# A change to a kernel

A Trainium2 kernel in raw Bass. Each change is traced through the code before it is run; then its result is given, and at the end why.

## The inputs

From the reference program:

~~~python
D_MODEL = 1024
BATCH = 1
SEQ = 512
DEPTH = 2
DEC_BATCH = 8
DEC_SEQ = 4
PAST_LEN = 2048
PAGE_SIZE = 128
N_META = 16
N_ATTN = (DEPTH + 1) // 2
N_SSM = DEPTH // 2
WINDOW = 128
BLOCK = WINDOW
HEAD_DIM = 128
ATTN_WIDTH = 2 * D_MODEL
N_HEADS = ATTN_WIDTH // HEAD_DIM
N_KV_HEADS = 4
GQA_GROUP = N_HEADS // N_KV_HEADS
ATTN_PROJ = ATTN_WIDTH + 2 * N_KV_HEADS * HEAD_DIM + ATTN_WIDTH
D_INNER = 2 * D_MODEL
SSM_HEAD_DIM = 64
SSM_HEADS = D_INNER // SSM_HEAD_DIM
D_STATE = 128
SSM_GROUPS = 4
CONV_W = 4
CONV_DIM = D_INNER + 2 * SSM_GROUPS * D_STATE
SSM_PROJ = D_INNER + CONV_DIM + SSM_HEADS
SSM_CHUNK = 128
EPS = 1e-6
kernel_name = "swa_sink_mamba2_interleaved_step"
_drawn_inputs = setup_inputs
def setup_inputs(seed: int = 0) -> dict:
    key = jax.random.key(seed)
    ks = jax.random.split(key, 24)
    f32 = jnp.float32
    w_buf = min(WINDOW, PAST_LEN)
    nrm = lambda k, shape, s=1.0: jax.random.normal(k, shape, f32) * s
    dt0 = jnp.exp(jax.random.uniform(ks[15], (N_SSM, SSM_HEADS), f32) * (math.log(0.1) - math.log(0.001)) + math.log(0.001))
    return {
        "x_prompt": nrm(ks[0], (BATCH, SEQ, D_MODEL)),
        "x_sample": nrm(ks[1], (DEC_BATCH, DEC_SEQ, D_MODEL)),
        "cache_k": nrm(ks[2], (N_ATTN, DEC_BATCH, w_buf, N_KV_HEADS, HEAD_DIM)),
        "cache_v": nrm(ks[3], (N_ATTN, DEC_BATCH, w_buf, N_KV_HEADS, HEAD_DIM)),
        "state_conv": nrm(ks[4], (N_SSM, DEC_BATCH, CONV_W - 1, CONV_DIM)),
        "state_ssm": nrm(ks[5], (N_SSM, DEC_BATCH, SSM_HEADS, SSM_HEAD_DIM, D_STATE), 0.1),
        "meta_tokens": nrm(ks[6], (N_META, D_MODEL)),
        "norm_w": 1.0 + nrm(ks[7], (DEPTH, D_MODEL), 0.02),
        "w_attn_in": nrm(ks[8], (N_ATTN, D_MODEL, ATTN_PROJ), D_MODEL ** -0.5),
        "q_norm_w": 1.0 + nrm(ks[9], (N_ATTN, HEAD_DIM), 0.02),
        "k_norm_w": 1.0 + nrm(ks[10], (N_ATTN, HEAD_DIM), 0.02),
        "attn_sinks": nrm(ks[11], (N_ATTN, N_HEADS), 0.5),
        "w_attn_out": nrm(ks[12], (N_ATTN, ATTN_WIDTH, D_MODEL), ATTN_WIDTH ** -0.5),
        "w_ssm_in": nrm(ks[13], (N_SSM, D_MODEL, SSM_PROJ), D_MODEL ** -0.5),
        "conv_w": nrm(ks[14], (N_SSM, CONV_W, CONV_DIM), CONV_W ** -0.5),
        "conv_b": nrm(ks[16], (N_SSM, CONV_DIM), 0.01),
        "dt_bias": dt0 + jnp.log(-jnp.expm1(-dt0)),
        "a_log": jnp.log(jax.random.uniform(ks[17], (N_SSM, SSM_HEADS), f32, 1.0, 16.0)),
        "d_skip": 1.0 + nrm(ks[18], (N_SSM, SSM_HEADS), 0.02),
        "ssm_norm_w": 1.0 + nrm(ks[19], (N_SSM, D_INNER), 0.02),
        "w_ssm_out": nrm(ks[20], (N_SSM, D_INNER, D_MODEL), D_INNER ** -0.5),
    }
def setup_inputs(seed=0):
    import zlib
    import numpy as np
    out = dict(_drawn_inputs(seed))
    spreads = {}
    factors = {'q_norm_w': 8.0,
     'attn_sinks': 64.0,
     'conv_b': 3.328,
     'd_skip': 15.302,
     'ssm_norm_w': 12.419}
    for name, (base, spread) in spreads.items():
        noise = np.random.default_rng([zlib.crc32(name.encode()), seed]).standard_normal(out[name].shape)
        drawn = base * np.exp(spread * noise) if base else spread * noise
        out[name] = __import__('jax').numpy.asarray(drawn.astype(out[name].dtype))
    for name, factor in factors.items():
        out[name] = (out[name] * factor).astype(out[name].dtype)
    return out
~~~

## The kernel

This version passes the check below. Parts that the changes do not touch are left out, as marked.

~~~python
from contextlib import ExitStack
import numpy as np
import concourse.bass as bass
from concourse import mybir
F32 = mybir.dt.float32
F32R = mybir.dt.float32r
ACT = mybir.ActivationFunctionType
ALU = mybir.AluOpType
P = 128
D_MODEL, SEQ, N_META, DEC_B, DEC_S = 1024, 512, 16, 8, 4
PROMPT = N_META + SEQ
SAMPLE = DEC_B * DEC_S
T = PROMPT + SAMPLE
HALF = T // 2
GROUPS = 4
HEADS = 4
WIDTH = HEADS * P
SSM_H = 8
KM = D_MODEL // P
XBC = 2048 + 2 * WIDTH
EPS = 1e-6
COL = [0, 16, 144, 272, 400, 528]
LEN = [16, 128, 128, 128, 128, 32]
ORDER = [5, 0, 1, 2, 3, 4]
UNITS = len(ORDER)
STAGES = 2 * GROUPS
HALO = 3
SEG = HALO + DEC_S
CONV_IN = HALO + PROMPT + DEC_B * SEG
CONV_OUT = CONV_IN - HALO
# ... lines 31 to 37 stand in the diff
SQUARE_ORDER = [1, 2, 3, 4, 0, 5]
STACK = 3 * SAMPLE
C_ID, C_MASK, C_CAUS, C_SMASK, C_LAST, C_BTOK, C_BEND, C_SUM4, C_RESET, C_SATT = np.cumsum(
    [0, 128, 256, 128, 32, 32, 8, 8, SAMPLE, T]).tolist()
C_END = C_SATT + DEC_B * P + SAMPLE
NEG = -1e30
def shape_constants():
# ... lines 45 to 48 left out
    c[:, C_MASK:C_MASK + 2 * P] = np.where((k > i) & (k <= i + P), 0, NEG)
# ... lines 50 to 63 left out
    c[:, C_SATT:C_SATT + DEC_B * P] = np.where((q // DEC_S == n // P) & (n % P > q % DEC_S), 0, NEG)
    m = np.arange(SAMPLE)[None, :]
    c[:, C_SATT + DEC_B * P:] = np.where((q // DEC_S == m // DEC_S) & (m % DEC_S <= q % DEC_S), 0, NEG)
# ... lines 67 to 81 left out
def plan():
    slabs, halves = [], []
    def add(kind, stage, count, tiles_per_slab):
        for i in range(count):
            slabs.append((kind, stage, i))
            if kind == "out" and stage >= GROUPS - 1:
                continue
            for t in range(tiles_per_slab * i, tiles_per_slab * (i + 1)):
                for half in range(2):
                    halves.append((kind, stage, t, half))
# ... lines 92 to 109 left out
def build(nc, x_prompt, x_sample, cache_k, cache_v, state_conv, state_ssm, meta_tokens, norm_w,
          w_attn_in, q_norm_w, k_norm_w, attn_sinks, w_attn_out, w_ssm_in, conv_w, conv_b, dt_bias,
          a_log, d_skip, ssm_norm_w, w_ssm_out, consts, y_prompt, y_sample, k_prompt, v_prompt,
          conv_prompt, ssm_prompt, k_sample, v_sample, conv_sample, ssm_sample, a_scratch):
    slabs, halves = plan()
    slab_no = {key: n for n, key in enumerate(slabs)}
# ... lines 116 to 124 left out
    def slab_source(n):
        kind, s, i = slabs[n]
        g = s % GROUPS
        if kind == "out":
            w = w_attn_out if s < GROUPS else w_ssm_out
            v = w[0, g * WIDTH:(g + 1) * WIDTH, i * 512:(i + 1) * 512]
            return [(0, 512, v.rearrange("(k p) n -> p k n", p=P))]
        w = (w_attn_in if s < GROUPS else w_ssm_in)[0].rearrange("(k p) n -> p k n", p=P)
        at = lambda c, n: w[:, :, c:c + n]
        if kind == "kv":
            return [(0, P, at(2048 + g * P, P)), (P, P, at(2560 + g * P, P))]
        if kind == "q":
            return [(0, 256, at(g * WIDTH + i * 256, 256))]
        if kind == "gate":
            return [(0, 256, at(3072 + g * WIDTH + i * 256, 256))]
# ... lines 140 to 143 left out
        if kind == "x":
            return [(0, 256, at(2048 + g * WIDTH + i * 256, 256))]
        return [(0, 256, at(g * WIDTH + i * 256, 256))]
    raw_count, raw_target = [0] * RAW_SLOTS, []
    for n in range(len(slabs)):
        raw_count[n % RAW_SLOTS] += 16 * len(slab_source(n))
        raw_target.append(raw_count[n % RAW_SLOTS])
# ... lines 151 to 154 left out
    with ctx:
        top = [nc.sbuf_base + -nc.sbuf_base % 32]
        def at(name, shape, dt=F32, offset=None):
            size = int(np.prod(shape[1:])) * 4
            size += -size % 32
            if offset is None:
                offset, top[0] = top[0], top[0] + size
            assert offset + size <= nc.sbuf_usable_end, (name, offset + size)
            where[name] = offset
            return nc.alloc_sbuf_tensor_at(name, shape, dt, offset=offset)
        where = {}
        cst = at("cst", [P, C_END])
# ... lines 167 to 206 left out
        og_hi1 = at("og_hi1", [P, HEADS, T], F32R, offset=where["q"])
        og_lo1 = at("og_lo1", [P, HEADS, T], F32R, offset=where["o"])
        ssum = at("ssum", [P, 8])
        end1 = top[0]
        xtok = at("xtok", [P, 6, D_MODEL], offset=where["gate"])
        tsq = [at(f"tsq{i}", [P, D_MODEL], offset=where["q"] + 4 * D_MODEL * i) for i in range(2)]
        partok = at("partok", [P, 2, P], offset=where["tok"])
        top[0] = base
        xc = at("xc", [P, HEADS, T])
        z = at("z", [P, HEADS, T])
        y = at("y", [P, HEADS, T])
        bc = at("bc", [P, 2, T])
        rb = [at(f"rb{i}", [P, CONV_IN]) for i in range(2)]
# ... lines 220 to 232 stand in the diff
        x_parts = at("x_parts", [STACK, WIDTH], F32R, offset=where["rb0"] + 32)
        b_parts = at("b_parts", [STACK, P], F32R, offset=where["rb1"] + 32)
        y_start = at("y_start", [P, HEADS, SAMPLE], offset=where["rb1"] + 32 + 4 * P)
        bmask = at("bmask", [STACK, DEC_B, P], F32R, offset=where["cv0"])
        tok2 = at("tok2", [P, 2, 6, 32])
        last = at("last", [P, 3, P], offset=where["sT0"])
        wend = at("wend", [P, 6, 32])
        ealast = at("ealast", [P, 5, 32])
        dtw = at("dtw", [SAMPLE, SSM_H])
        dec_s = at("dec_s", [P, 16, DEC_B])
        dec_in = at("dec_in", [SAMPLE, 2, 16, DEC_B], offset=where["sT1"])
        ea_s = at("ea_s", [P, 16, SAMPLE])
        cn = at("cn", [P, 6, 27])
        y_hi = at("y_hi", [P, HEADS, T], F32R, offset=where["y"])
        y_lo = at("y_lo", [P, HEADS, T], F32R, offset=where["z"])
        rg = at("rg", [P, T], offset=where["xdt"])
        conv_tok = at("conv_tok", [24, 768], offset=where["xw"])
        conv_new = at("conv_new", [27, 768], offset=where["seg1"])
        t1, t2, t3, t4 = (at(f"dt_t{i}", [32, T], offset=where["y"] + 4 * T * i) for i in range(4))
        dtT = at("dtT", [32, T], offset=where["z"])
        aT = at("aT", [32, T], offset=where["z"] + 4 * T)
        ea_in = at("ea_in", [SAMPLE, 2, 16, SAMPLE], offset=where["z"] + 8 * T)
        xsum = at("xsum", [P, T], offset=where["vT"])
        sqx = [at(f"sqx{i}", [P, T], offset=where[f"sq{i}"]) for i in range(2)]
        yout = [at(f"yout{i}", [P, 5, P], offset=where["bc"] + 2560 * i) for i in range(2)]
# ... lines 258 to 261 left out
        pO = ctx.enter_context(nc.psum_tensor("pO", [P, 2, 512], F32))
        flat = lambda t: t[:, :, :].rearrange("p a b -> p (a b)")
        fS, fT, fO = flat(pS), flat(pT_), flat(pO)
        misc = pO[:, 1, :]
        def sem(name):
            return ctx.enter_context(nc.semaphore(name))
# ... lines 268 to 284 left out
        silu_ready, og_ready, og_hi, og_lo = sem("silu_ready"), sem("og_ready"), sem("og_hi"), sem("og_lo")
        dve_step, act_step = sem("dve_step"), sem("act_step")
        neg_a, qs_ready = sem("neg_a"), sem("qs_ready")
        dt_e, dt_u, dt_ln, a_ready, a_out = (sem(n) for n in ("dt_e", "dt_u", "dt_ln", "a_ready", "a_out"))
        dt_tr, dt_tok, last_done, last_ready, dec_ready = (sem(n) for n in ("dt_tr", "dt_tok", "last_done", "last_ready", "dec_ready"))
# ... lines 290 to 296 stand in the diff
        b_ready, bmask_ready = sem("b_ready"), sem("bmask_ready")
        skip_ready = sem("skip_ready")
        sx_ready = sem("sx_ready")
# ... lines 300 to 307 stand in the diff
        yz_ready, sqy_ready, ssy_done, rg_ready, yn_ready = (
            sem(n) for n in ("yz_ready", "sqy_ready", "ssy_done", "rg_ready", "yn_ready"))
        fs_tr, fs_ready, fs_out = sem("fs_tr"), sem("fs_ready"), sem("fs_out")
        yt_done, yout_ready = sem("yt_done"), sem("yout_ready")
        y_out = [sem(f"y_out{i}") for i in range(2)]
        ident = cst[:, C_ID:C_ID + P]
# ... lines 314 to 328 left out
        def colsum(c):
            return 16 if c == 5 else 17 if c == 0 else (c - 1) * 4
        def fill_pairs(g):
            return (0, 1, 2) if g + 1 < GROUPS else (0,)
        def seg_no(u):
# ... lines 334 to 340 stand in the diff
        @block.sync
        def _(sp):
            for i in range(X_PARTS):
                cols = slice(i * D_MODEL // X_PARTS, (i + 1) * D_MODEL // X_PARTS)
                sp.dma_start(xtok[:, 0:4, cols], x_prompt[0].rearrange("(c p) d -> p c d", p=P)[:, :, cols]).then_inc(s_x[i], 16)
            issued = [0]
            def load_slabs(upto):
                while issued[0] < upto:
# ... lines 349 to 353 left out
                    for c0, w, src in slab_source(n):
                        sp.dma_start(dst[:, :, c0:c0 + w], src).then_inc(w_raw[n % RAW_SLOTS], 16)
                    issued[0] += 1
            load_slabs(2)
            def load_cache(g, which):
                dst, src, s = ((kc, cache_k, kc_in), (vc, cache_v, vc_in))[which]
                sp.dma_start(dst[:, :, :], src[0, :, :, g, :].rearrange("b j d -> j b d")).then_inc(s, 16)
            load_cache(0, 0)
            load_slabs(3)
            sp.dma_start(cst[:, P:C_END], consts[:, P:C_END]).then_inc(s_const, 16)
            sp.dma_start(sinks[:, :], attn_sinks[0, :].partition_broadcast(P)).then_inc(s_small, 16)
            for h in range(HEADS):
                src = attn_sinks[0, :].rearrange("(g h) -> h g", h=HEADS)[h]
                sp.dma_start(sink_rows[32 * h:32 * h + 32, :], src.partition_broadcast(32),
                             allow_slow_non_contiguous=True).then_inc(s_small, 16)
            load_cache(0, 1)
            def load_ssm_scalars():
                for half in range(2):
                    src = d_skip[0, :].rearrange("(t e) -> e t", e=2)[half]
                    sp.dma_start(dskip[64 * half:64 * half + 64, :], src.partition_broadcast(64),
# ... lines 374 to 378 left out
            for s in range(GROUPS):
                load_slabs(slab_no[("gate", s, 1)] + 1)
# ... lines 381 to 390 left out
                load_slabs(slab_no[("gate", s, 1)] + 2)
# ... lines 392 to 394 left out
                if s in (1, 2):
                    dst, src = ((k_sample, cache_k), (v_sample, cache_v))[s - 1]
                    sp.dma_start(dst[0, :, 0:P - DEC_S], src[0, :, DEC_S:P]).then_inc(cache_out, 16)
                if s == 2:
                    load_ssm_scalars()
            load_slabs(slab_no[("x", GROUPS, 0)] + 1)
            sc = state_conv[0].rearrange("b k c -> (b k) c")
            def final_dst(g):
                return ssm_prompt[0, 0, SSM_H * g:SSM_H * (g + 1)].rearrange("h p n -> (h p) n").rearrange(
                    "(t r) n -> r t n", r=P)
            for g in range(GROUPS):
                s = GROUPS + g
                if g:
                    sp.wait_ge(b_done, UNITS * g)
                else:
                    sp.wait_ge(rs_ready, 2)
                for c0, w, d0 in ((g * WIDTH, WIDTH, 0), (2048 + g * P, P, WIDTH), (2560 + g * P, P, WIDTH + P)):
                    sp.dma_start(conv_tok[:, d0:d0 + w], sc[:, c0:c0 + w]).then_inc(ci_in, 16)
# ... lines 413 to 423 stand in the diff
                    sp.dma_start(final_dst(g - 1), sT[0][:, :].rearrange("p (t n) -> p t n", t=HEADS)).then_inc(fs_out, 16)
                if g == 0:
                    load_slabs(slab_no[("x", s, 1)] + 1)
# ... lines 427 to 432 stand in the diff
                    sp.dma_start(conv_sample[0].rearrange("b k c -> (b k) c")[:, c0:c0 + w],
# ... lines 434 to 445 stand in the diff
            for t in range(KM):
                sp.wait_ge(yout_ready, t + 1)
                sp.dma_start(y_prompt[0].rearrange("(c p) d -> p c d", p=P)[:, :, t * P:(t + 1) * P],
                             yout[t % 2][:, 0:4, :]).then_inc(y_out[t % 2], 16)
                sp.dma_start(y_sample.rearrange("b s d -> (b s) d")[:, t * P:(t + 1) * P],
                             yout[t % 2][0:32, 4, :]).then_inc(y_out[t % 2], 16)
            sp.wait_ge(cache_out, 32)
# ... lines 453 to 460 stand in the diff
        @block.gpsimd
        def _(pool):
            pool.memset(ones[:, :], 1.0).then_inc(ones_ready, 1)
            pool.memset(eps[:, 0:1], EPS).then_inc(ones_ready, 1)
            pool.memset(eps[:, 1:2], EPS * P).then_inc(ones_ready, 1)
            pool.memset(c_own[:, :], 0.0).then_inc(c_zero, 1)
            done = [0]
            def split_lo(upto):
                while done[0] < upto:
                    n = done[0]
                    m = slab_elems[slabs[n][0]]
                    pool.wait_ge(w_hi, n + 1)
                    if n >= LO_SLOTS:
                        pool.wait_ge(p_done, slab_done(n - LO_SLOTS))
                    for c in range(0, m, LO_PIECE):
                        piece = slice(c, c + LO_PIECE)
                        ins = pool.tensor_tensor(w_lo_buf[n % LO_SLOTS][:, piece], raw[n % RAW_SLOTS][:, piece],
                                                 w_hi_buf[n % HI_SLOTS][:, piece].bitcast(F32), ALU.subtract)
                    ins.then_inc(w_lo, 1)
                    done[0] += 1
            def decay_state(g, u):
                if u >= 2:
                    pool.wait_ge(b_done, UNITS * g + u + 1)
                    pool.wait_ge(st_done, 5 * g + u - 1)
                    k = ORDER[u] - 1
                    st = state[:, :].rearrange("p (e d) -> p e d", e=SSM_H)
                    by = ealast[:, k, SSM_H * g:SSM_H * (g + 1)].unsqueeze(2).to_broadcast([P, SSM_H, 64])
                    pool.tensor_tensor(st, st, by, ALU.mult).then_inc(decayed, 1)
            split_lo(slab_no[("out", GROUPS - 1, 1)] + 1)
            for k in range(1, KM - 2):
# ... lines 491 to 494 left out
                pool.tensor_tensor(xsum[:, :], first[:, :], sqx[k % 2][:, :], ALU.add).then_inc(sx_ready, 1)
                if k == 3:
                    split_lo(slab_no[("dt", GROUPS, 0)] + 1)
            for g in range(GROUPS):
                s = GROUPS + g
# ... lines 500 to 517 stand in the diff
            done = [0]
            steps = [0]
            def link(ins):
                steps[0] += 1
                ins.then_inc(act_step, 1)
                act.wait_ge(act_step, steps[0])
# ... lines 524 to 535 left out
            act.dma_start(ident, consts[:, C_ID:C_ID + P]).then_inc(s_ident, 16)
            act.dma_start(xtok[0:16, 4, :], meta_tokens).then_inc(s_xs, 16)
            act.dma_start(xtok[0:32, 5, :], x_sample.rearrange("b s d -> (b s) d")).then_inc(s_xs, 16)
            for src, r0, n, j in (
# ... lines 540 to 544 left out
            ):
                act.dma_start(partok[r0:r0 + n, j, :], src).then_inc(s_par, 16)
# ... lines 547 to 553 left out
            def norm_scale(layer):
                act.wait_ge(ssx_done, layer + 1)
                v = rs[:, :].rearrange("p (h t) -> p h t", h=2)
                sums = pO[:, :, 0:HALF] if layer else fO[:, X_AT:X_AT + T].rearrange("p (h t) -> p h t", h=2)
# ... lines 558 to 572 left out
            for k in range(KM):
                act.wait_ge(x_tr, k + 1)
                src = fS if k % 2 == 0 else fT
                act.activation(x[:, k, :], src[:, X_AT:X_AT + T], ACT.Copy).then_inc(x_ready, 1)
# ... lines 577 to 619 left out
            def copy_o(s, u):
# ... lines 621 to 625 left out
                act.activation(o[:, :, COL[c]:COL[c] + n],
                               pO[:, 0, 0:4 * n].rearrange("p (h n) -> p h n", h=HEADS),
# ... lines 628 to 722 left out
            def silu_conv(g, i):
# ... lines 724 to 726 left out
                act.wait_ge(conv_done, k + 1)
# ... lines 728 to 730 left out
                act.activation(dst[:, PROMPT:T].rearrange("p (b s) -> p b s", b=DEC_B),
                               cv[k % 2][:, PROMPT + HALO:CONV_IN].rearrange("p (b s) -> p b s", s=SEG)[:, :, 0:DEC_S],
# ... lines 733 to 748 left out
                    act.activation(y[:, t, :], xc[:, t, :], ACT.Copy,
                                   scale=dskip[:, 4 * g + t:4 * g + t + 1]).then_inc(skip_ready, 1)
            def load_a(g, u):
                c, i = ORDER[u], seg_no(u)
                n = LEN[c]
                if i == 0 and g:
# ... lines 755 to 764 stand in the diff
                    act.wait_ge(d_done, 5 * g + u - 2)
                elif g:
                    act.wait_ge(d_done, 5 * (g - 1) + u + 2)
                src = a_scratch[SSM_H * g:SSM_H * (g + 1), COL[c]:COL[c] + P].rearrange("(t e) n -> e t n", e=2)
                for i in range(2):
                    act.dma_start(ec[u % 2][64 * i:64 * i + 64, :, :],
                                  src[i].partition_broadcast(64)).then_inc(ec_in[u % 2], 16)
# ... lines 772 to 775 left out
            for g in range(GROUPS):
# ... lines 777 to 793 left out
                load_a(g, 0)
# ... lines 795 to 799 left out
                if g == 0:
# ... lines 801 to 804 left out
                    act.activation(ea_s[:, :, :].rearrange("p t b -> p (t b)"), pO[:, 0, :], ACT.Exp)
                    for n, c0, c1 in ((P, 1, 5), (16, 0, 1), (SAMPLE, 5, 6)):
                        ins = act.activation(wend[0:n, c0:c1, :], wend[0:n, c0:c1, :], ACT.Exp)
                    ins.then_inc(dec_ready, 1)
                def decays(u):
# ... lines 810 to 816 stand in the diff
                def start_decay(u):
                    act.wait_ge(ec_in[u % 2], 32 * (2 * g + (u - 2) // 2 + 1))
                    act.activation(ec[u % 2][:, :, :], ec[u % 2][:, :, :], ACT.Exp).then_inc(ec_ready, 1)
                act.wait_ge(b_ready, g + 1)
                for b in range(DEC_B):
                    ins = act.activation(bmask[:, b, :], b_parts[:, :].bitcast(F32), ACT.Copy,
                                         scale=cst[0:STACK, C_BTOK + b:C_BTOK + b + 1])
                ins.then_inc(bmask_ready, 1)
                for b in range(DEC_B):
                    if b == 4:
                        load_a(g, 2)
# ... lines 828 to 836 left out
                    if b == 0 and g:
                        act.wait_ge(fs_out, 16 * g)
                    act.activation(sT[b % 4][:, :], pO[:, b % 2, :], ACT.Copy).then_inc(sT_ready, 1)
                split_hi()
                act.wait_ge(yo_done, 3 * g + 2)
# ... lines 842 to 850 stand in the diff
                        load_ec(g, u + 1)
                for t in range(HEADS):
                    act.wait_ge(p_evac, tile_done("z", s, t))
                    act.activation(z[:, t, N_META:T], z[:, t, N_META:T], ACT.Silu).then_inc(silu_ready, 1)
                def square_y(part):
# ... lines 856 to 858 left out
                def scale_y(part):
# ... lines 860 to 862 left out
                    link(act.activation(v, pS[:, part, 0:n], ACT.Ln, bias=eps[:, 0:1], scale=1.0 / WIDTH))
# ... lines 864 to 878 left out
            for t in range(KM):
# ... lines 880 to 882 left out
                src = fS if t % 2 == 0 else fT
                act.activation(yout[t % 2][:, 0:4, :].rearrange("p c d -> p (c d)"), src[:, 0:512], ACT.Copy)
                act.activation(yout[t % 2][0:32, 4, :], src[0:32, 512:640], ACT.Copy).then_inc(yout_ready, 1)
        @block.tensor
        def _(pe):
            def project(kind, s, tile, half):
                j = half_no[(kind, s, tile, half)]
                per = per_slab[kind]
                n = slab_no[(kind, s, tile // per)]
# ... lines 892 to 926 left out
            def sum_tokens():
                for c in SQUARE_ORDER:
                    n = LEN[c]
                    pe.wait_ge(tsq_ready, SQUARE_ORDER.index(c) + 1)
                    mm = pe.matmul(fO[:, X_AT + COL[c]:X_AT + COL[c] + n], ssum[0:n, c:c + 1].to_broadcast([n, P]),
                                   ident[0:n, 0:n], start=True, stop=True)
                mm.then_inc(ssx_done, 1)
            def sum_x():
                pe.wait_ge(sx_ready, KM - 1)
                for half in range(2):
                    mm = pe.matmul(pO[:, half, 0:HALF], ones[:, :], xsum[:, half * HALF:(half + 1) * HALF],
# ... lines 938 to 960 left out
            pe.transpose(misc[:, 0:122], partok[0:122, 0, :], ident[0:122, 0:122])
            pe.transpose(misc[:, 128:160], partok[0:32, 1, :], ident[0:32, 0:32]).then_inc(par_tr, 1)
            pe.wait_ge(s_xs, 32)
            for k in range(KM):
# ... lines 965 to 969 left out
                for c in range(6):
# ... lines 971 to 973 left out
                    mm = pe.transpose(dst[:, d0:d0 + n], xtok[0:n, r, k * P:(k + 1) * P], ident[0:n, 0:n])
                mm.then_inc(x_tr, 1)
            def sum_q(s, h):
                pe.wait_ge(sq_ready, 4 * s + h + 1)
                src = sq[h % 2]
                for c in range(1, 5):
                    pe.matmul(misc[:, colsum(c) + h:colsum(c) + h + 1], src[:, COL[c]:COL[c] + P],
                              ones[:, 0:1], start=True, stop=True)
                pe.matmul(misc[0:16, 17 + h:18 + h], src[:, 0:16], ones[:, 0:1], start=True, stop=True)
                pe.matmul(misc[32 * h:32 * h + 32, 16:17], src[:, PROMPT:T], ones[:, 0:1],
# ... lines 984 to 1006 left out
            def transposes(s, u):
# ... lines 1008 to 1015 left out
                if c == 5:
                    for b in range(DEC_B):
                        pe.transpose(fT[:, b * P:(b + 1) * P], p[:, b * P:(b + 1) * P], ident)
                    mm = pe.transpose(misc[0:32, 64:192], p[:, 1024:1056], ident)
                elif c == 0:
                    for h in range(HEADS):
                        mm = pe.transpose(fT[0:16, h * 16:h * 16 + 16], p[0:16, h * 256:h * 256 + 16], ident[0:16, 0:16])
                else:
                    first = keys_of(c)[1] - P
                    for h in range(HEADS):
                        pe.transpose(fT[0:first, h * P:(h + 1) * P], p[:, h * 256:h * 256 + first], ident)
                        mm = pe.transpose(fT[:, 512 + h * P:512 + (h + 1) * P],
                                          p[:, h * 256 + first:h * 256 + first + P], ident)
                mm.then_inc(t_done, 1)
            def values(s, u):
# ... lines 1031 to 1036 left out
                if c == 5:
                    dst = pO[:, 0, 0:P]
# ... lines 1039 to 1041 left out
                elif c == 0:
                    mm = pe.matmul(pO[:, 0, 0:64], tok[0:16, 4, :], pT[0:16, 0:64], start=True, stop=True)
                else:
                    first = keys_of(c)[1] - P
                    v0 = tok[0:16, 4, :] if c == 1 else tok[:, c - 2, :]
                    pe.matmul(pO[:, 0, :], v0, pT[0:first, 0:512], start=True, stop=False)
                    mm = pe.matmul(pO[:, 0, :], tok[:, c - 1, :], pT[:, 512:1024], start=False, stop=True)
                mm.then_inc(pv_done, 1)
            for s in range(GROUPS):
# ... lines 1051 to 1068 left out
                for b in range(DEC_B):
                    mm = pe.transpose(fT[:, b * P:(b + 1) * P], kc[:, b, :], ident)
# ... lines 1071 to 1075 left out
                for c in range(1, 5):
                    pe.transpose(fT[:, (c - 1) * P:c * P], vT[:, COL[c]:COL[c] + P], ident)
                pe.transpose(fT[0:16, 512:640], vT[:, 0:16], ident)
                pe.transpose(fT[0:32, 640:768], vT[:, PROMPT:T], ident)
                pe.transpose(fT[:, 768:896], kT[:, COL[4]:COL[4] + P], ident)
                pe.transpose(fT[0:32, 896:1024], kT[:, PROMPT:T], ident).then_inc(tok_tr, 1)
# ... lines 1082 to 1113 left out
            def part_a(g, u):
# ... lines 1115 to 1126 left out
                pe.transpose(pS[0:n, 0, P:2 * P], bc[:, 0, cols], ident)
                for t in range(HEADS):
                    mm = pe.transpose(pS[0:n, 1, t * P:(t + 1) * P], xc[:, t, cols], ident)
                mm.then_inc(a_done, 1)
            def start_states(g, fill):
# ... lines 1132 to 1134 left out
                        b = 4 * i + j
                        pe.wait_ge(sT_ready, DEC_B * g + b + 1)
                        mm = pe.matmul(pT_[SAMPLE * j:SAMPLE * (j + 1), 1, :], c_own[:, b * SAMPLE:(b + 1) * SAMPLE],
                                       sT[j][:, :], start=(i == 0), stop=(i == 1))
                    mm.then_inc(yo_done, 1)
                pe.wait_ge(cn_new, g + 1)
# ... lines 1141 to 1147 stand in the diff
                            pe.wait_ge(dec_ready, 1)
                        else:
# ... lines 1150 to 1156 stand in the diff
                            pe.wait_ge(sn_done, DEC_B * g + 2 * pair + i - 1)
                        else:
                            pe.wait_ge(xw_done, UNITS * g + 1)
                            pe.wait_ge(bmask_ready, g + 1)
                        for t in (2 * i, 2 * i + 1):
                            mm = pe.matmul(pS[:, i, (t % 2) * 256:(t % 2 + 1) * 256], x_parts[:, t * P:(t + 1) * P],
# ... lines 1163 to 1168 left out
            def turn_y(g):
                pe.wait_ge(yo_copied, g + 1)
                for t in range(HEADS):
                    mm = pe.matmul(pT_[:, 1, t * SAMPLE:(t + 1) * SAMPLE], sT[1][:, t * P:(t + 1) * P],
                                   cst[:, C_SUM4:C_SUM4 + SAMPLE], start=True, stop=True)
                mm.then_inc(yo_done, 1)
            def part_b(g, u):
# ... lines 1176 to 1179 left out
                if c:
                    pe.wait_ge(m_done, 5 * g + seg_no(u) + 1)
                    if u >= 4:
                        pe.wait_ge(d_done, 5 * g + u - 2)
                    elif u >= 2:
                        pe.wait_ge(d_done, 5 * g + 1)
# ... lines 1186 to 1192 stand in the diff
                if c:
                    pe.wait_ge(st_done, 5 * g + u - 1)
                    if u >= 3:
                        pe.wait_ge(yoff_read, 4 * g + u - 2)
                    for t in range(HEADS):
                        pe.matmul(pO[:, 1, t * P:(t + 1) * P], state[:, t * P:(t + 1) * P], bc[:, 1, cols],
# ... lines 1199 to 1201 left out
                pe.matmul(pO[:, 0, :], btok[0:n, v % 2, :], xw[0:n, v % 2, :], start=True, stop=True).then_inc(b_done, 1)
# ... lines 1203 to 1209 left out
            def final_state(g):
                pe.wait_ge(st_done, 5 * (g + 1))
                pe.wait_ge(rg_ready, 2 * (g + 1))
                for t in range(HEADS):
                    mm = pe.transpose(pS[:, 1, t * P:(t + 1) * P], state[:, t * P:(t + 1) * P], ident)
                mm.then_inc(fs_tr, 1)
            for g in range(GROUPS):
# ... lines 1217 to 1224 left out
                for i in range(6):
                    mm = pe.transpose(pS[:, 0, i * 24:(i + 1) * 24], conv_tok[:, i * P:(i + 1) * P], ident[0:24, 0:24])
# ... lines 1227 to 1237 left out
                if g == 0:
                    pe.wait_ge(a_ready, 1)
                    for i, src in enumerate((dtT, aT)):
                        for c in range(6):
                            mm = pe.transpose(pS[0:LEN[c], 1, i * 192 + c * 32:i * 192 + c * 32 + 32],
                                              src[:, COL[c]:COL[c] + LEN[c]], ident[0:32, 0:32])
# ... lines 1244 to 1246 left out
                if g == 0:
                    pe.wait_ge(dt_tok, 3)
                    pe.wait_ge(decin_ready, 1)
                    pe.matmul(pS[:, 1, 0:128], ident[:, P - 1:P].to_broadcast([P, P]),
                              tok2[:, 1, 1:5, :], start=True, stop=True)
                    pe.matmul(pS[:, 1, 128:160], ident[0:16, 15:16].to_broadcast([16, P]),
                              tok2[0:16, 1, 0, :], start=True, stop=True)
                    pe.matmul(pS[0:32, 1, 160:192], cst[0:32, C_LAST:C_LAST + 32], tok2[0:32, 1, 5, :],
                              start=True, stop=True)
                    pe.wait_ge(rs_ready, 2)
                    for i in range(2):
                        pe.matmul(pO[64 * i:64 * i + 64, 0, :], ones[0:32, 0:64], ea_in[:, i, :, :],
# ... lines 1259 to 1269 left out
                pe.wait_ge(conv_done, 6 * (g + 1))
# ... lines 1271 to 1274 left out
                for i in range(6):
                    mm = pe.transpose(fT[0:27, i * P:(i + 1) * P], cn[:, i, :], ident)
# ... lines 1277 to 1298 left out
            def result(t):
# ... lines 1300 to 1307 left out
                for c in range(1, 5):
                    pe.transpose(dst[:, (c - 1) * P:c * P], x[:, t, COL[c]:COL[c] + P], ident)
                pe.transpose(dst[0:32, 512:640], x[:, t, PROMPT:T], ident).then_inc(yt_done, 1)
# ... lines 1311 to 1318 left out
        def _(dve):
# ... lines 1320 to 1347 left out
            def soft_max(s, u):
# ... lines 1349 to 1354 left out
                if c == 5:
                    dve.tensor_tensor_reduce(sm[b][:, 0:1024], fS, cst[:, C_SATT:C_SATT + 1024], 1.0, 2 * NEG,
                                             ALU.add, ALU.max, mx[:, b, 0:1])
                    link(dve.tensor_tensor_reduce(sm[b][:, 1024:1056], misc[:, 32:64],
                                                  cst[:, C_SATT + 1024:C_SATT + 1056], 1.0, 2 * NEG,
# ... lines 1360 to 1363 left out
                else:
                    _, nk, m0 = keys_of(c)
                    for h in range(HEADS):
                        ins = dve.tensor_tensor_reduce(sm[b][0:n, h * 256:h * 256 + nk], fS[0:n, h * 256:h * 256 + nk],
                                                       cst[0:n, C_MASK + m0:C_MASK + m0 + nk], 1.0, 2 * NEG,
# ... lines 1369 to 1468 left out
            dve.memset(rb[0][:, 0:HALO], 0.0)
            dve.memset(rb[1][:, 0:HALO], 0.0)
            link(dve.memset(rb[2][:, 0:HALO], 0.0))
# ... lines 1472 to 1486 left out
            def dt_third():
# ... lines 1488 to 1491 left out
                dve.tensor_tensor_scan(aT[:, :], cst[0:32, C_RESET:C_RESET + T], t1[:, :], 0.0,
                                       ALU.mult, ALU.add).then_inc(a_ready, 1)
            def conv_in(g, i, half):
                r = rb[i % 3]
                kind, tile = ("bc", i) if i < 2 else ("x", i - 2)
                new = r[:, HALO + PROMPT:CONV_IN].rearrange("p (b s) -> p b s", s=SEG)
                b = bank(kind, GROUPS + g, tile, half)
# ... lines 1499 to 1504 stand in the diff
                dve.tensor_tensor(r[:, HALO + HALF:HALO + PROMPT], b[:, 0:m], rs[:, HALF:PROMPT], ALU.mult)
                dve.tensor_tensor(new[:, :, HALO:SEG], b[:, m:HALF].rearrange("p (b s) -> p b s", b=DEC_B),
                                  rs[:, PROMPT:T].rearrange("p (b s) -> p b s", b=DEC_B),
                                  ALU.mult).then_inc(p_evac, 1)
            def conv_tap(g, i, tap):
                k = 6 * g + i
                r, w, ct = rb[i % 3], cv[k % 2], conv_tile(g, i)
                if tap == 0:
                    new = r[:, HALO + PROMPT:CONV_IN].rearrange("p (b s) -> p b s", s=SEG)
                    dve.wait_ge(hal_tr, g + 1)
                    at_ = [4, 5][i] if i < 2 else i - 2
                    link(dve.tensor_copy(new[:, :, 0:HALO], pS[:, 0, at_ * 24:(at_ + 1) * 24].rearrange(
# ... lines 1517 to 1521 left out
                    dve.tensor_copy(cn[:, at_, 0:HALO], r[:, PROMPT:PROMPT + HALO])
                    dve.tensor_copy(cn[:, at_, HALO:27].rearrange("p (b s) -> p b s", b=DEC_B), new[:, :, DEC_S:SEG])
# ... lines 1524 to 1529 left out
                else:
                    ins.then_inc(conv_done, 1)
# ... lines 1532 to 1534 left out
            def conv_last(g):
                i, k = 5, 6 * g + 5
                r, w, ct = rb[i % 3], cv[k % 2], conv_tile(g, i)
                new = r[:, HALO + PROMPT:CONV_IN].rearrange("p (b s) -> p b s", s=SEG)
# ... lines 1539 to 1547 left out
                dve.tensor_copy(new[:, :, 0:HALO], pS[:, 0, 3 * 24:4 * 24].rearrange("p (b s) -> p b s", b=DEC_B))
# ... lines 1549 to 1552 left out
                dve.tensor_copy(cn[:, 3, 0:HALO], r[:, PROMPT:PROMPT + HALO])
                dve.tensor_copy(cn[:, 3, HALO:27].rearrange("p (b s) -> p b s", b=DEC_B), new[:, :, DEC_S:SEG])
                taps(HALF, CONV_OUT).then_inc(conv_done, 1)
# ... lines 1556 to 1559 left out
            def heads(t, n):
                return t.rearrange("p (e d) -> p e d", e=SSM_H)
            def per_head(t, n, d=64):
                return t.unsqueeze(2).to_broadcast([n, SSM_H, d])
            def prepare(g, u):
                c, v = ORDER[u], UNITS * g + u
                n, b = LEN[c], v % 2
                hs = slice(SSM_H * g, SSM_H * (g + 1))
                dve.wait_ge(a_done, v + 1)
                if v >= 2:
                    dve.wait_ge(b_done, v - 1)
                mask = cst[0:32, C_SMASK:C_SMASK + 32] if c == 5 else cst[0:n, C_CAUS:C_CAUS + n]
# ... lines 1572 to 1591 left out
                link(dve.tensor_tensor(heads(xdt[0:n, b, :], n), heads(pS[0:n, 1, :], n),
                                       per_head(tok2[0:n, 0, c, hs], n), ALU.mult))
                dve.tensor_tensor(heads(xw[0:n, b, :], n), heads(xdt[0:n, b, :], n),
                                  per_head(wend[0:n, c, hs], n), ALU.mult).then_inc(xw_done, 1)
            def mix(g, u):
                c, v = ORDER[u], UNITS * g + u
# ... lines 1598 to 1604 stand in the diff
                c = ORDER[u]
                if c == 5:
                    return
                dve.wait_ge(b_done, UNITS * g + u + 1)
                if c == 0:
                    if g:
                        dve.wait_ge(fs_tr, g)
                    dve.tensor_copy(state[:, :], pO[:, 0, :]).then_inc(st_done, 1)
                    return
                dve.wait_ge(decayed, 4 * g + u - 1)
                dve.tensor_tensor(state[:, :], state[:, :], pO[:, 0, :], ALU.add).then_inc(st_done, 1)
            def add_skip(g, u):
# ... lines 1617 to 1619 left out
                dve.wait_ge(b_done, v + 1)
# ... lines 1621 to 1631 left out
                dve.tensor_tensor(e, e, of(pO[:, 1, :]), ALU.mult).then_inc(yoff_read, 1)
# ... lines 1633 to 1655 left out
            for g in range(GROUPS):
# ... lines 1657 to 1705 left out
                if g == 0:
# ... lines 1707 to 1711 left out
                    end = cst[0:32, C_BEND:C_BEND + 8].unsqueeze(1).to_broadcast([32, 16, DEC_B])
                    for i in range(2):
                        a_s = tok2[0:32, 1, 5, :].rearrange("p (t e) -> p e t", e=2)[:, i, :]
                        dve.tensor_tensor(ea_in[:, i, :, :], a_s.unsqueeze(2).to_broadcast([32, 16, SAMPLE]),
                                          ident[0:32, 0:32].unsqueeze(1).to_broadcast([32, 16, SAMPLE]), ALU.mult)
# ... lines 1717 to 1737 left out
                    dve.wait_ge(dt_tr, 1)
                evac_z()
                prepare(g, 0)
                evac_z()
                for pair in range(DEC_B // 2):
                    for i in range(2):
# ... lines 1744 to 1750 stand in the diff
                        ins.then_inc(sn_done, 1)
                    if pair in fill_pairs(g):
                        evac_z()
                    if pair == 2:
                        mix(g, 0)
                prepare(g, 1)
# ... lines 1757 to 1781 left out
_INS = ["x_prompt", "x_sample", "cache_k", "cache_v", "state_conv", "state_ssm", "meta_tokens", "norm_w",
# ... lines 1783 to 1786 left out
def kernel(**inputs):
# ... lines 1788 to 1791 left out
    for name in _INS + ["consts"]:
        a = np.ascontiguousarray(shape_constants() if name == "consts" else inputs[name])
        arrays[f"in_{name}"] = a
        args.append(nc.dram_tensor(f"in_{name}", a.shape, mybir.dt.from_np(a.dtype), kind="ExternalInput").ap())
    for i, shape in enumerate(_OUTS):
        args.append(nc.dram_tensor(f"out_{i}", shape, F32, kind="ExternalOutput").ap())
    args.append(nc.dram_tensor("a_scratch", (32, T), F32, kind="Internal").ap())
# ... lines 1799 to 1801 left out
~~~

## The check

Each version is built for the chip and then run in the instruction-level simulator with its race detector on. The run must end, and the outputs must be finite and agree with the reference within bounds. A version can fail by a data race, a semaphore race, a deadlock, NaN or inf, wrong values, a read of memory that it has not written, or a refusal by the build. The simulator fills memory that was never written with NaN and refuses most reads of bytes that still belong to an earlier tile. The race detector takes semaphore waits and drains, with what follows from them, as order. Queue order serves between TensorE's matmuls and transposes, except in the row-tile case below; on another engine it does not order a compute instruction's write after an earlier compute instruction's read, whatever the distance. It also counts as data races, when nothing orders them, two engines on one PSUM bank and 32-partition quadrant, reads included; two matmuls from different row tiles of one tiling mode into one bank and quadrant; and two Pool instructions in which different Q7 cores both read or both write the same 16 partitions, the cores being counted from each operand's start partition. A wait on an engine's compute instruction covers its earlier compute instructions. Most reads of SBUF or PSUM bytes last written under another tensor's name are refused, padding included.

## Change 1, to the kernel above

~~~diff
--- before.py
+++ after.py
@@ -31,7 +31,7 @@
 W_SLAB = 2048
 RAW_SLOTS, HI_SLOTS, LO_SLOTS = 2, 3, 2
 LO_PIECE = 512
-STATE_SLOTS = 6
+SEG_SLOTS = 3
 EARLY = COL[4]
 X_AT = 512 - COL[4]
 X_PARTS = 4
@@ -220,13 +220,15 @@
         rb.append(at("rb2", [P, CONV_IN], offset=where["cst"] + 4 * C_SATT))
         cv = [at(f"cv{i}", [P, CONV_IN]) for i in range(2)]
         seg = [at(f"seg{i}", [P, SSM_H, P]) for i in range(2)]
+        seg.append(at("seg2", [P, SSM_H, P], offset=where["cst"] + 4 * C_SATT))
         xdt = at("xdt", [P, 2, WIDTH])
         xw = at("xw", [P, 2, WIDTH])
         cbm = at("cbm", [P, 2, P])
         btok = at("btok", [P, 2, P])
         state = at("state", [P, WIDTH])
         ec = [at(f"ec{i}", [P, HEADS, P]) for i in range(2)]
-        s_in = [at(f"s_in{i}", [P, HEADS, P]) for i in range(STATE_SLOTS)]
+        s_in = [at(f"s_in{i}", [P, HEADS, P]) for i in range(DEC_B - 2)]
+        s_in += [at(f"s_in{6 + i}", [P, HEADS, P], offset=where["seg2"] + 4 * WIDTH * i) for i in range(2)]
         sT = [at(f"sT{i}", [P, WIDTH]) for i in range(2)]
         sT += [at("sT2", [P, WIDTH], offset=where["xdt"] + 4 * WIDTH), at("sT3", [P, WIDTH], offset=where["xw"] + 4 * WIDTH)]
         c_own = at("c_own", [P, DEC_B * SAMPLE])
@@ -290,7 +292,7 @@
         decin_ready = sem("decin_ready")
         ci_in, hal_tr, conv_done, act_ready = sem("ci_in"), sem("hal_tr"), sem("conv_done"), sem("act_ready")
         cn_tr, cn_new, cn_out = sem("cn_tr"), sem("cn_new"), sem("cn_out")
-        e_in = [sem(f"e_in{i}") for i in range(2)]
+        e_in = [sem(f"e_in{i}") for i in range(SEG_SLOTS)]
         ec_in = [sem(f"ec_in{i}") for i in range(2)]
         ec_ready, yoff_read = sem("ec_ready"), sem("yoff_read")
         clamped, decayed = sem("clamped"), sem("decayed")
@@ -300,8 +302,8 @@
         seg_done, l_done, m_done = sem("seg_done"), sem("l_done"), sem("m_done")
         a_done, xw_done, b_done = sem("a_done"), sem("xw_done"), sem("b_done")
         st_done, d_done = sem("st_done"), sem("d_done")
-        sn_in = [sem(f"sn_in{i}") for i in range(STATE_SLOTS)]
-        sn_out = [sem(f"sn_out{i}") for i in range(STATE_SLOTS)]
+        sn_in = [sem(f"sn_in{i}") for i in range(DEC_B)]
+        sn_out = [sem(f"sn_out{i}") for i in range(DEC_B)]
         c_zero, c_own_ready, yo_copied = sem("c_zero"), sem("c_own_ready"), sem("yo_copied")
         str_done, sT_ready, outer_done, sn_done, yo_done = (
             sem(n) for n in ("str_done", "sT_ready", "outer_done", "sn_done", "yo_done"))
@@ -334,7 +336,7 @@
             return u - 1 if u else 0
         def seg_landed(g, u):
             i = seg_no(u)
-            return e_in[i % 2], 16 * ((2 if i % 2 else 3) * g + i // 2 + 1)
+            return e_in[i % SEG_SLOTS], 16 * ((1 if i % SEG_SLOTS == 2 else 2) * g + i // SEG_SLOTS + 1)
         def part_of(part):
             return slice(EARLY, T) if part else slice(N_META, EARLY)
         block = ctx.enter_context(nc.Block())
@@ -413,11 +415,10 @@
                 rows = lambda t, b: t[0, b, SSM_H * g:SSM_H * (g + 1)].rearrange(
                     "h p n -> (h p) n").rearrange("(t r) n -> r t n", r=P)
                 def load_state(b):
-                    u = DEC_B * g + b
-                    if u >= STATE_SLOTS:
-                        sp.wait_ge(sn_out[u % STATE_SLOTS], 16 * (u // STATE_SLOTS))
-                    sp.dma_start(s_in[u % STATE_SLOTS][:, :, :], rows(state_ssm, b)).then_inc(sn_in[u % STATE_SLOTS], 16)
-                for b in range(STATE_SLOTS):
+                    if g:
+                        sp.wait_ge(sn_out[b], 16 * g)
+                    sp.dma_start(s_in[b][:, :, :], rows(state_ssm, b)).then_inc(sn_in[b], 16)
+                for b in range(DEC_B - 2):
                     load_state(b)
                 if g:
                     sp.wait_ge(fs_ready, g)
@@ -427,6 +428,9 @@
                     sp.wait_ge(a_ready, 1)
                     sp.dma_start(a_scratch, aT[:, :]).then_inc(a_out, 16)
                 load_slabs(slab_no[("z", s, 1)] + 1)
+                sp.wait_ge(conv_done, 6 * (g + 1))
+                for b in (6, 7):
+                    load_state(b)
                 sp.wait_ge(cn_new, g + 1)
                 for c0, w, d0 in ((g * WIDTH, WIDTH, 0), (2048 + g * P, P, WIDTH), (2560 + g * P, P, WIDTH + P)):
                     sp.dma_start(conv_prompt[0, 0, :, c0:c0 + w], conv_new[0:3, d0:d0 + w]).then_inc(cn_out, 16)
@@ -434,12 +438,8 @@
                                  conv_new[3:27, d0:d0 + w]).then_inc(cn_out, 16)
                 load_slabs(slab_no[("z", s, 1)] + 2)
                 for b in range(DEC_B):
-                    u = DEC_B * g + b
                     sp.wait_ge(sn_done, DEC_B * g + 2 * (b // 2 + 1))
-                    sp.dma_start(rows(ssm_sample, b), s_in[u % STATE_SLOTS][:, :, :]).then_inc(sn_out[u % STATE_SLOTS], 16)
-                    if b + 1 == DEC_B - STATE_SLOTS:
-                        for later in range(STATE_SLOTS, DEC_B):
-                            load_state(later)
+                    sp.dma_start(rows(ssm_sample, b), s_in[b][:, :, :]).then_inc(sn_out[b], 16)
                 load_slabs(min(slab_no[("z", s, 1)] + 4, len(slabs)))
             sp.wait_ge(fs_ready, GROUPS)
             sp.dma_start(final_dst(GROUPS - 1), sT[0][:, :].rearrange("p (t n) -> p t n", t=HEADS)).then_inc(fs_out, 16)
@@ -453,8 +453,8 @@
             sp.wait_ge(kv_out, 16 * 18 * GROUPS)
             sp.wait_ge(a_out, 16)
             sp.wait_ge(cn_out, 96 * GROUPS)
-            for i in range(STATE_SLOTS):
-                sp.wait_ge(sn_out[i], 16 * len(range(i, DEC_B * GROUPS, STATE_SLOTS)))
+            for b in range(DEC_B):
+                sp.wait_ge(sn_out[b], 16 * GROUPS)
             sp.wait_ge(fs_out, 16 * GROUPS)
             for i in range(2):
                 sp.wait_ge(y_out[i], 32 * (KM // 2))
@@ -500,18 +500,18 @@
                 split_lo(slab_no[("z", s, 1)] + 1)
                 for u, c in enumerate(ORDER):
                     n = LEN[c]
-                    if u == (2 if g + 1 < GROUPS else 5):
+                    if u == (2 if g + 1 < GROUPS else 3):
                         split_lo(slab_no[("z", s, 1)] + 2)
                     if u != 1:
                         pool.wait_ge(dt_tok, 3)
                         pool.wait_ge(*seg_landed(g, u))
-                        e = seg[seg_no(u) % 2][0:n, :, 0:n]
+                        e = seg[seg_no(u) % SEG_SLOTS][0:n, :, 0:n]
                         a_j = tok2[0:n, 1, c, SSM_H * g:SSM_H * (g + 1)].unsqueeze(2).to_broadcast([n, SSM_H, n])
                         pool.tensor_tensor(e, e, a_j, ALU.subtract).then_inc(seg_done, 1)
                     decay_state(g, u - 1)
-                    if u == 4 and g + 1 < GROUPS:
-                        split_lo(slab_no[("z", s, 1)] + 3)
                 decay_state(g, UNITS - 1)
+                if g + 1 < GROUPS:
+                    split_lo(slab_no[("z", s, 1)] + 3)
             split_lo(len(slabs))
         @block.scalar
         def _(act):
@@ -755,10 +755,14 @@
                     act.wait_ge(b_done, UNITS * g)
                 if i == 1:
                     act.wait_ge(cn_out, 96 * (g + 1))
-                if i >= 2:
-                    act.wait_ge(b_done, UNITS * g + (u - 2 if u > 3 else 0) + 1)
+                if i == 2:
+                    for b in (6, 7):
+                        act.wait_ge(sn_out[b], 16 * (g + 1))
+                if i >= 3:
+                    act.wait_ge(b_done, UNITS * g + (3 if i == 4 else 1))
                 src = a_scratch[SSM_H * g:SSM_H * (g + 1), COL[c]:COL[c] + n]
-                act.dma_start(seg[i % 2][0:n, :, 0:n], src.partition_broadcast(n)).then_inc(e_in[i % 2], 16)
+                act.dma_start(seg[i % SEG_SLOTS][0:n, :, 0:n],
+                              src.partition_broadcast(n)).then_inc(e_in[i % SEG_SLOTS], 16)
             def load_ec(g, u):
                 c = ORDER[u]
                 if u >= 4:
@@ -810,7 +814,7 @@
                     w = 5 * g + seg_no(u)
                     n = LEN[ORDER[u]]
                     act.wait_ge(seg_done, w + 1)
-                    e = seg[seg_no(u) % 2][0:n, :, 0:n]
+                    e = seg[seg_no(u) % SEG_SLOTS][0:n, :, 0:n]
                     act.activation(e, e, ACT.Relu, scale=-1.0).then_inc(clamped, 1)
                     act.wait_ge(clamped, w + 1)
                     act.activation(e, e, ACT.Exp, scale=-1.0).then_inc(l_done, 1)
@@ -842,9 +846,11 @@
                 act.activation(sT[1][:, :], pT_[:, 1, :], ACT.Copy).then_inc(yo_copied, 1)
                 for u in range(2, UNITS):
                     decays(u)
-                    if u + 1 < UNITS:
-                        load_a(g, u + 1)
+                    if u == 2:
+                        load_a(g, 3)
+                        load_a(g, 4)
                     if u == 3:
+                        load_a(g, 5)
                         split_hi()
                     start_decay(u)
                     if 4 <= u + 1 < UNITS:
@@ -1141,7 +1147,7 @@
                 for pair in range(DEC_B // 2):
                     for b in (2 * pair, 2 * pair + 1):
                         w = DEC_B * g + b
-                        pe.wait_ge(sn_in[w % STATE_SLOTS], 16 * (w // STATE_SLOTS + 1))
+                        pe.wait_ge(sn_in[b], 16 * (g + 1))
                         if b >= 2:
                             pe.wait_ge(sT_ready, w - 1)
                         elif g == 0:
@@ -1150,7 +1156,7 @@
                             pe.wait_ge(d_done, 5 * g)
                             pe.wait_ge(st_done, 5 * g)
                         for t in range(HEADS):
-                            mm = pe.transpose(pO[:, b % 2, t * P:(t + 1) * P], s_in[w % STATE_SLOTS][:, t, :], ident)
+                            mm = pe.transpose(pO[:, b % 2, t * P:(t + 1) * P], s_in[b][:, t, :], ident)
                         mm.then_inc(str_done, 1)
                     for i in range(2):
                         if pair:
@@ -1186,7 +1192,7 @@
                     for e in range(SSM_H):
                         r, c0 = 64 * (e % 2), e // 2 * P
                         mm = pe.matmul(pT_[r:r + 64, v % 2, c0:c0 + n], xdt[0:n, v % 2, e * 64:(e + 1) * 64],
-                                       seg[seg_no(u) % 2][0:n, e, 0:n], start=True, stop=True)
+                                       seg[seg_no(u) % SEG_SLOTS][0:n, e, 0:n], start=True, stop=True)
                 if c == 5:
                     mm.then_inc(b_done, 1)
                     return
@@ -1499,6 +1505,8 @@
                 if half == 0:
                     if 6 * g + i >= 3:
                         dve.wait_ge(conv_done, 6 * g + i - 2)
+                    if g and i == 2:
+                        dve.memset(r[:, 0:HALO], 0.0)
                     dve.tensor_tensor(r[:, HALO:HALO + HALF], b, rs[:, 0:HALF], ALU.mult).then_inc(p_evac, 1)
                     return
                 m = PROMPT - HALF
@@ -1598,7 +1606,7 @@
                 n = LEN[c]
                 dve.wait_ge(l_done, 5 * g + seg_no(u) + 1)
                 dve.wait_ge(xw_done, v + 1)
-                e = seg[seg_no(u) % 2][0:n, :, 0:n]
+                e = seg[seg_no(u) % SEG_SLOTS][0:n, :, 0:n]
                 dve.tensor_tensor(e, e, cbm[0:n, v % 2, 0:n].unsqueeze(1).to_broadcast([n, SSM_H, n]),
                                   ALU.mult).then_inc(m_done, 1)
             def new_state(g, u):
@@ -1744,7 +1752,7 @@
                         dve.wait_ge(outer_done, DEC_B * g + 2 * pair + i + 1)
                         for b in (2 * pair, 2 * pair + 1):
                             for t in (2 * i, 2 * i + 1):
-                                st = s_in[(DEC_B * g + b) % STATE_SLOTS][:, t, :]
+                                st = s_in[b][:, t, :]
                                 c0 = (t % 2) * 256 + (b % 2) * P
                                 ins = dve.scalar_tensor_tensor(st, st, dec_s[:, 4 * g + t, b:b + 1],
                                                                pS[:, i, c0:c0 + P], ALU.mult, ALU.add)
~~~

### Trace

1. Hunks in order.
 - `STATE_SLOTS = 6` goes and `SEG_SLOTS = 3` comes.
 - `seg2` is placed at `where["cst"] + 4 * C_SATT`. `s_in6` and `s_in7` lie inside `seg2`.
 - `e_in` grows to 3 semaphores, and `sn_in` and `sn_out` to 8 each. `seg_landed` counts modulo 3.
 - SP: `load_state(b)` has a fixed slot. States 6 and 7 load after `conv_done`. Stores and final waits are per `b`.
 - Pool: the last group's `split_lo(... + 2)` moves from u=5 to u=3. `split_lo(... + 3)` moves behind `decay_state(g, UNITS - 1)`.
 - ACT: `load_a` gets new waits and slots. Segments 2 and 3 are issued at u=2, segment 4 at u=3.
 - PE and DVE: indices change, and a `memset` of the rb2 halo is added for g>=1, i=2.

2. Addresses. The cumulative sums give C_RESET=624 and C_SATT=624+560=1184, so C_END=1184+1024+32=2240. The tail is 1056 floats, 4224 bytes. `seg2` takes 8*128*4=4096 bytes. `s_in6` takes bytes 0..2047 of it and `s_in7` takes 2048..4095. The offset 4736 is a multiple of 32. C_SUM4 and C_RESET lie below it and stay intact. The six other `s_in` tiles keep their space, so nothing grows. rb2 has CONV_IN=3+528+56=587 floats, 2348 bytes, all under `seg2`.

3. Are the mask constants beyond rb2 still wanted when `s_in7` is loaded? They are read as `cst[:, C_SATT:C_SATT + 1024]` by DVE in `soft_max`, in the attention stages. SP waits `conv_done` >= 6 first, an increment of DVE issued after attention, and that wait covers DVE's earlier reads. Closed.

4. Semaphore counts for segments. `seg_no` gives u=0→0, 2→1, 3→2, 4→3, 5→4, so the slots are 0,1,2,0,1. Slots 0 and 1 get two DMAs a group, slot 2 gets one. `(1 if i % SEG_SLOTS == 2 else 2) * g + i // SEG_SLOTS + 1` at g=1: i=0→3, i=3→4, i=1→3, i=4→4, i=2→2. At g=3: i=2→4, i=4→8. These match. Could two DMAs share one semaphore in flight? i=3 waits `b_done` 6g+1, behind Pool's use of i=0. i=4 waits `b_done` 6g+3, behind u=2, the user of i=1. No.

5. State semaphores. `sn_in[b]` rises once per group, and PE waits 16*(g+1). The next load waits `sn_out[b]` 16*(g+1), whose store follows `sn_done`, which follows PE's transpose and outer product. ACT's wait on `sn_out[6]` at 16*(g+1) precedes the next group's sT copies, on which the next `sn_done` and store depend. No increment can slip past a wait. The final waits are 16*4, equal to the stores.

6. rb2 against `s_in6` and `s_in7` in one group. Conv tiles 2 and 5 use rb2. `conv_done` 6(g+1) is put on the last tap of tile 5 (in group 0 on `taps(HALF, CONV_OUT)`), and the `cn` copies from `r` are earlier on DVE. SP loads only after it. Does this wait hang SP? SP has already issued `a_scratch` and both z slabs, and the following `cn_new` wait needs PE's transposes of `cn`, themselves behind conv. No new dependence.

7. `s_in6` and `s_in7` against `seg2` in one group. `load_a` at i=2 waits `sn_out[6]` and `sn_out[7]`. Each store waits `sn_done` 8g+8, which follows DVE's update and PE's reads. The store's semaphore at its full count means that the data has landed, per the Trainium skill on DMA semaphores, so the source has been read. Closed for the race. For a hang: ACT blocks at u=2, after its eight sT copies and `yo_copied`. The `sn_done` chain uses those copies, `bmask`, and `l_done` of u=0 for `mix(g, 0)`, all earlier on ACT. SP reaches the stores after `load_slabs(... + 2)`, whose slot was freed by Pool's split of the z slabs at the group's head. No cycle.

8. `seg2` against the next group's rb2. The last reader is PE in `part_b(g, 3)`. The next write is `dve.memset(r[:, 0:HALO], 0.0)` with the evacuation behind it. `conv_done` 6(g+1) says nothing about PE. DVE's `new_state(g, u)` waits `b_done` 6g+u+1 for u=3, and `add_skip` waits it too. Whether conv_in(g+1, 2, 0) comes later on DVE is in the left-out lines 1757 to 1781. The printed Pool move bears on it: the split of slab z1+2 now follows `decay_state(g, 5)`, which waits `b_done` 6g+6. If x0 of the next group is that slab or a later one, its projection, and thus conv_in of tile 2, follows every seg read. The slab order itself is left out. No printed line shows an early write.

9. Halo contents. After group 0, bytes 0..11 of rb2 hold seg2 data. The memset at i=2 rewrites them under rb2's name. Tile 5 finds them still zero, since nothing loads there before `conv_done` 6(g+1). HALO to PROMPT is written by both halves, the sample columns by `new[:, :, HALO:SEG]`, their halos by the tap-0 copy. All 587 columns are covered. The memset reaches the taps through the linked copy in `conv_tap`, whose wait covers earlier DVE work. The Trainium skill warns that DRAIN does not make a same-engine read after write safe, and the link is the needed wait. rb0 and rb1 keep their halos because aliases start at +32.

10. seg1 now holds u=5 and also `conv_new`. Could conv_new of g+1 be written while PE reads seg1 in `part_b(g, 5)`? `conv_new` is filled from PE's transposes of `cn` in the next group, in PE order after `part_b(g, 5)`; waiting on them covers the earlier matmuls. `load_a` at i=1 waits `cn_out` 96(g+1). seg0's last user is u=4, and i=0 waits `b_done` 6g. Closed.

11. ACT's waits for hang. At u=3 the old `load_a(g, 4)` waited 6g+(4-2)+1=6g+3, and the new `load_a(g, 5)` waits the same at the same place. At u=2 the value 6g+1 is also as before, now on segment 3. `start_decay(2)` has been issued when u=3 waits. Each unit's segment is issued before its `decays`: 3 and 4 at u=2, 5 at u=3.

12. Pool in the last group. At u=3 slab z1+1 needs `w_hi`, and `p_done` of slab z0, four halves of z. `split_hi()` before ACT's u loop supplied this slab in g<3 by Pool's u=2, and the call is unconditional. `fill_pairs(3)` is `(0,)`, so z0 may finish later: the visible `evac_z` calls are two plus one fill. The fourth half must come before `part_b(3, 3)`, as that needs `seg_done` of u=3, behind the split. Where the rest of z is projected is left out. One fill beside unit 1 or 2 suffices. Open but mild.

13. Pool's later split in g<3. Would PE project slab z1+2 before `part_b(g, 5)`? It would hang then, but the fill schedule is left out. SP's `+ 4` load waits only the split of z1+1, done at u=2. ACT's split at u=3 needs raw z1+2, whose slot was freed by z1. No printed cycle.

14. Weighing. Aliases, counts and segment order close on printed lines. The riskiest new access is DVE's halo memset and evacuation into rb2 over `seg2`, ordered by `b_done` waits in `new_state` and by Pool's split behind `decay_state(g, UNITS - 1)`. The remaining risks are a hang from the two moved splits and, less, a race in step 8. The forecast is a pass.

Verdict before the run: it passes the check (chance of passing: 74 in 100).

### Result

The version passed the check. It also gave the right result on a Trainium2 chip.

## Why change 1 passed

A near version read memory that it had not written, or went out of bounds:

~~~text
RuntimeError: Attempt to read data for sbuf tensor rb2_113 (id: 70) accessed memory that's potentially conflicting with
  - seg2_118 (line 164, 
~~~

From that version to this one:

~~~diff
--- before.py
+++ after.py
@@ -1506,4 +1506,6 @@
                     if 6 * g + i >= 3:
                         dve.wait_ge(conv_done, 6 * g + i - 2)
+                    if g and i == 2:
+                        dve.memset(r[:, 0:HALO], 0.0)
                     dve.tensor_tensor(r[:, HALO:HALO + HALF], b, rs[:, 0:HALF], ALU.mult).then_inc(p_evac, 1)
                     return
~~~

The easiest place to break is the three-column halo of rb2. `seg2` and rb2 both start at `where["cst"] + 4 * C_SATT`. The prologue zeroes the halo once with `link(dve.memset(rb[2][:, 0:HALO], 0.0))`. In group 0 the states 6 and 7, then segment i=2, are loaded over the same bytes. For g>=1, `conv_in` writes only from column HALO on, while the convolution also reads columns 0 to 2. `if g and i == 2:` with `dve.memset(r[:, 0:HALO], 0.0)` rewrites them under rb2's name. The linked copy in `conv_tap` follows before the taps. Tile 5 shares rb2 and needs no second memset, because SP loads states 6 and 7 only after `sp.wait_ge(conv_done, 6 * (g + 1))`.

The near version differs only by lacking that memset, and its message names a read of rb2 conflicting with seg2. The halo read in a group after the first is the likely pair. The deciding rule is the check's: most reads of SBUF or PSUM bytes last written under another tensor's name are refused. On a chip the near version would probably have used stale seg2 values as the zero history (not run).

The trace in hindsight. The forecast was right, and step 9 decided it: it found the overwritten halo and the memset that restores it. One phrase there is false: "HALO to PROMPT is written by both halves". The two halves write columns HALO to HALO + PROMPT, 3 to 530; with 56 sample columns and 3 halo columns the total is still 587. Steps 8, 12 and 13 rested on left-out lines: the slab order, where z is projected, and where the next `conv_in` stands. The simulator pass shows no race on seg2 and no hang from the moved Pool splits there, and the chip run also gave the right result. Step 14 ranked the halo memset rightly, but named only its ordering against seg2 readers; the zeroing itself is what the near run tests.

To carry over. When a new tensor is laid over a buffer that keeps a once-initialised border across loop trips, and covers that border, check that every later trip rewrites that border under the buffer's own name before reading it, and that the overlay is loaded only after the last read in the trip.
